# A change to a kernel

A Trainium2 kernel in raw Bass. Each change is traced through the code before it is run; then its result is given, and at the end why.

## The inputs

From the reference program:

~~~python
D_MODEL = 2048
BATCH = 1
SEQ = 256
DEPTH = 1
MEM_LEN = 256
RWKV_HEADS = 16
RWKV_HEAD_DIM = 64
RWKV_WIDTH = RWKV_HEADS * RWKV_HEAD_DIM
ATT_Q_HEADS = 16
ATT_KV_HEADS = 4
ATT_HEAD_DIM = 64
ATT_WIDTH = ATT_Q_HEADS * ATT_HEAD_DIM
ATT_KV_WIDTH = ATT_KV_HEADS * ATT_HEAD_DIM
MIX_WIDTH = RWKV_WIDTH + ATT_WIDTH
WINDOW = 128
BLOCK = 128
DECAY_RANK = 96
ICLR_RANK = 96
VRES_RANK = 64
GATE_RANK = 256
GN_EPS = 64e-5
RWKV_COLS = 3 * RWKV_WIDTH + 2 * DECAY_RANK + 2 * ICLR_RANK + GATE_RANK
IN_COLS = RWKV_COLS + ATT_WIDTH + 2 * ATT_KV_WIDTH
N_BUCKETS = 32
MAX_DISTANCE = 128
XATT_HEADS = 4
XATT_HEAD_DIM = 128
XATT_WIDTH = XATT_HEADS * XATT_HEAD_DIM
N_GROUPS = 4
EXPERTS_PER_GROUP = 8
TOP_K = 2
D_EXPERT = 512
EPS = 1e-6
NEG_INF = -1e30
kernel_name = "hymba_rwkv7_swa_hmoe_encoder"
~~~

The reference program's inputs, by name, type and shape:

~~~text
x: float32 [1, 256, 2048]
mem: float32 [1, 256, 2048]
w_in: float32 [1, 2048, 5248]
shift_prev: float32 [1, 3712]
shift_next: float32 [1, 3712]
decay_w0: float32 [1, 2, 1024]
decay_w2: float32 [1, 2, 96, 1024]
iclr_a0: float32 [1, 2, 1024]
iclr_a2: float32 [1, 2, 96, 1024]
gate_w2: float32 [1, 256, 1024]
vres_v0: float32 [0, 1024]
vres_w1: float32 [0, 1024, 64]
vres_w2: float32 [0, 64, 1024]
k_k: float32 [1, 1024]
k_a: float32 [1, 1024]
r_k: float32 [1, 1024]
ln_x_gain: float32 [1, 1024]
ln_x_bias: float32 [1, 1024]
att_sink: float32 [1, 16]
att_out_gain: float32 [1, 1024]
rel_bias_table: float32 [32, 16]
w_out: float32 [1, 2048, 2048]
norm_mix: float32 [1, 2048]
norm_xatt: float32 [1, 2048]
mem_norm: float32 [1, 2048]
xatt_wq: float32 [1, 2048, 512]
xatt_wk: float32 [1, 2048, 512]
xatt_wv: float32 [1, 2048, 512]
xatt_wo: float32 [1, 512, 2048]
norm_moe: float32 [1, 2048]
router_coarse_w: float32 [1, 2048, 4]
router_coarse_b: float32 [1, 4]
router_fine_w: float32 [1, 2048, 32]
router_fine_b: float32 [1, 4, 8]
expert_w_gate: float32 [1, 4, 8, 2048, 512]
expert_w_up: float32 [1, 4, 8, 2048, 512]
expert_w_down: float32 [1, 4, 8, 512, 2048]
final_norm: float32 [2048]
~~~

## The kernel

This version passes the check below. Parts that the changes do not touch are left out, as marked.

~~~python
import math
from contextlib import ExitStack
import numpy as np
import concourse.bass as bass
from concourse import mybir
F32 = mybir.dt.float32
I32 = mybir.dt.int32
ALU = mybir.AluOpType
ACT = mybir.ActivationFunctionType
AX = mybir.AxisListType
ds = bass.ds
P = 128
D, T, TB = 2048, 256, 2
KD = D // P
C = 1024
CT = C // P
# ... lines 17 to 19 left out
AH = 16
BAND = 3 * P
XH, XD = 4, 128
NE, NG, EPG, F = 32, 4, 8, 512
# ... lines 24 to 28 left out
SLOT = KD * F
ID, BO, MK, SM, SU, ON, IO, TV, LT, HB, TH, IC = 0, 128, 256, 512, 768, 896, 1024, 1088, 1092, 1156, 1157, 1161
# ... lines 31 to 62 left out
class Chain:
# ... lines 64 to 68 left out
    def sync(self):
        self.eng.wait_ge(self.sem, self.base + self.n)
    def link(self, ins):
        self.add(ins)
        self.sync()
    def enter(self, i, per):
        self.before = self.base + self.n
# ... lines 76 to 80 left out
    def leave(self, per, times):
        assert self.n == per, (self.n, per)
        self.base, self.n = self.before + per * times, 0
def encoder(nc, a, out):
    with ExitStack() as ctx:
# ... lines 86 to 89 left out
        ring = sb("ring", [P, 3, SLOT])
        wide = sb("wide", [P, SLOT])
        hnT = wide[:, 0:SLOT // 2].rearrange("p (c t) -> p c t", t=T)
        tokA = sb("tokA", [P, TB, D])
        rest = sb("rest", [P, 40 * T])
        rkv = rest[:, 0:24 * T].rearrange("p (c t) -> p c t", t=T)
# ... lines 96 to 98 left out
        tmp = sb("tmp", [P, 2064])
# ... lines 100 to 105 left out
        ps = ctx.enter_context(nc.psum_tensor("ps", [P, 8, 512], F32))
        ident = cst[:, ID:ID + P]
# ... lines 108 to 118 left out
        raw = tmp[:, 1536:2052].rearrange("p (i t) -> p i t", t=T + 2)
        qT = tokAf[:, 0:2048].rearrange("p (i t) -> p i t", t=T)
        kx = tokAf[:, 2048:3072].rearrange("p (g e t) -> p g e t", g=2, e=2)
        vtok = tokAf[:, 3072:3584].rearrange("p (b n) -> p b n", b=2)
        sht = tokAf[:, 3584:4096].rearrange("p (i t) -> p i t", t=T)
        praw = ring[:, 2, 0:256].rearrange("p (i n) -> p i n", i=2)
        plow = ring[0:2, 2, 256:256 + 4 * DR]
        late = ring[:, 2, :]
        bias = late[:, 0:4 * BAND].rearrange("p (i e j) -> p i e j", i=2, e=2)
        prob = late[:, 1536:2560].rearrange("p (i e j) -> p i e j", i=2, e=2)
        probT = late[:, 2560:3584].rearrange("p (i e b q) -> p i e b q", i=2, e=2, b=2)
# ... lines 130 to 135 left out
        negm = late[:, 5136:5168].rearrange("p (b h) -> p b h", b=2)
        den = late[:, 5168:5200].rearrange("p (b h) -> p b h", b=2)
        skt = late[:, 5200:5232].rearrange("p (b h) -> p b h", b=2)
        sinkb = late[:, 5232:5248]
        yajunk = late[:, 0:2048].rearrange("p (b c) -> p b c", b=2)
        ya = late[:, 5632:7680].rearrange("p (b c) -> p b c", b=2)
        sht_late = late[:, 7680:8192].rearrange("p (i t) -> p i t", t=T)
# ... lines 143 to 160 left out
        ew = tokAf[:, 0:4096].rearrange("p (i t) -> p i t", t=T)
        (KKR, SQ, CS0, CS1, Q0, Q1, QA, E_R0, E_B0, E_A0, E_R1, E_B1, E_A1, KD0, KD1, BON) = range(16)
# ... lines 163 to 205 left out
        wrel = nc.dram_tensor("wrel", (AH, 512), F32)
        h_dram = nc.dram_tensor("h_dram", (T, D), F32)
        FIN = ((0, 0, 0), (0, 0, 1), (0, 1, 0), (0, 1, 1), (1, 0, 0), (1, 0, 1), (1, 1, 0), (1, 1, 1))
# ... lines 209 to 221 stand in the diff
        where = [0, 1, 2] + [(n + 1) % 2 for n in range(3, 11)] + [(n + 1) % 3 for n in range(11, 19)]
        uses = [where[:n + 1].count(where[n]) for n in range(19)]
        static = [where.count(s) for s in range(3)]
        pieces = [8 if n in (3, 4) else 1 for n in range(19)]
        arrived = [16 * sum(pieces[m] for m in range(n + 1) if where[m] == where[n]) for n in range(19)]
        begun = [max(arrived[n] for n in range(19) if where[n] == s) for s in range(3)]
        L_OUT, L_K, L_V, L_Q, L_O = 11, 15, 16, 17, 18
        landed = [sem(f"landed{s}") for s in range(3)]
        used = [sem(f"used{s}") for s in range(3)]
        names = """x_in0 x_in1 first_std first_hn part0 part1 part2 cst_in par_in par_in_pool lora_in rel_in wrel_out bias_in0 bias_in1 x2_in mem_in gain_in route_in
        gathered h_out landed_b up_rest dn_lo dn_hi out_done zeroed prm_tr prm_ok dve_chain dve_chain2 act_chain
        sq_done ln_done std_done rw_nrm rw_vare rw_std hn_done hn_tr hn_ev_a hn_ev_v tile_mm tile_ev tile_sh lora_act
        lora_mm lora_ev v_tr v_ev rel_mm rel_ok sc_mm sc_sum sc_max pr_done pt_tr pt_ev o_mm ya_done ya_sq ya_hn
        ya_tr ya_ev rw_sq rw_n2 rw_bonus_in rw_bon rw_q rw_exp rw_prep rw_n2e rw_y0e rw_gram rw_mask rw_gnow rw_v0 rw_sums rw_pv rw_kv rw_x0
        rw_x0ev rw_pt rw_pte rw_rh rw_tte rw_plus rw_xf rw_xe rw_y0 rw_s rw_se rw_ys rw_yp
        rw_mu rw_dsq rw_var rw_out op_mm op_add xk_mm xk_ev xs_mm xs_max xs_exp xs_p xs_tr xs_trev xo_mm xo_ev
# ... lines 238 to 248 stand in the diff
        PLACE_USES = (3 * NE // 4, 3 * NE // 4, 3 * NE // 4, 3 * NE // 4 - 1)
        OLD = {"w_s": ("sc_sum", 17), "w_step": ("sc_max", 16), "w_t": ("pr_done", 16), "w_s7": ("pt_tr", 16), "w_p1": ("pt_ev", 16)}
# ... lines 251 to 272 left out
        def rows(eng, part, done="par_in"):
# ... lines 274 to 283 left out
            for i, r, src in todo[part::3]:
                dst = plow[r:r + 1] if i == 2 else praw[r:r + src.shape[0], i, 0:src.shape[1]]
                eng.dma_start(dst, src).then_inc(S[done], 16)
        @block.sync
        def _(sp):
# ... lines 289 to 294 left out
            for n in range(19):
                s = where[n]
                src, w = stream[n]
                dst = slot_d(s) if w == D else slot_k(s, w)
# ... lines 299 to 322 left out
            def down(m, e):
                dst = PLACE[m % 4].rearrange("p (h x) -> p h x", h=2)
# ... lines 325 to 328 left out
            def put_ahead(n):
                k0, home = AHEAD[n]
                k1 = AHEAD[n + 1][0] if n + 1 < len(AHEAD) else KD
                sp.dma_start(home, columns("wu", 1)[:, F * k0:F * k1]).then_inc(S["up_rest"], 16)
# ... lines 333 to 363 left out
            sp.wait_ge(used[0], static[0])
# ... lines 365 to 368 left out
            for q in range(4):
                dst = PLACE[3].rearrange("p (k q n) -> p k q n", q=4, n=F)[:, :, q]
                src = a["wg"][1].rearrange("(p k q) n -> p k q n", p=P, q=4)[:, :, q]
                sp.wait_ge(S["xw_mm"], 2 * q + 2)
                if q == 3:
                    sp.wait_ge(S["xs_tr"], XH)
                    put_ahead(2)
                    for b in range(TB):
# ... lines 377 to 384 stand in the diff
            rows_ = a["wd"][1].rearrange("(h p c) n -> p h c n", h=2, p=P)
# ... lines 386 to 434 left out
        def _(pool):
# ... lines 436 to 440 left out
            pool.memset(raw[:, :, T + 1:T + 2], 0.0).then_inc(S["zeroed"], 1)
# ... lines 442 to 445 left out
            pool.wait_ge(used[2], 1)
            for dst, src in ((bucket, a["bucket"]), (relT, a["rel_bias_table"]), (band, a["band"])):
                pool.dma_start(dst, src).then_inc(S["rel_in"], 16)
            pool.dma_start(sinkb, bass.AP(tensor=a["att_sink"].tensor, offset=0, ap=[[0, P], [1, AH]])).then_inc(S["rel_in"], 16)
# ... lines 450 to 462 stand in the diff
                pool.wait_ge(S["rw_mask"], n + 1)
                pool.tensor_tensor(PRN[1][:, n % 4, :, 1, :], GB[:, n % 4, :, 0, :], eye, ALU.add).then_inc(S["rw_plus"], 1)
                if n % 4 == 3:
                    for b in range(TB):
# ... lines 467 to 524 left out
        def stat(n, k):
            return st[:, n * 6 + 2 * k:n * 6 + 2 * k + 2]
        NORMS = [(tokA, tokB, tokB, hnT, P_MIX), (memtok, memjunk, memtok, memT, P_MEM),
# ... lines 528 to 532 left out
        def _(act):
# ... lines 534 to 548 left out
            def std(n, turn_, ready, value, width=D):
                act.wait_ge(S[ready], value)
                A(stat(n, 2), stat(n, 0), ACT.Ln, scale=1.0 / width, bias=eps).then_inc(S["ln_done"], 1)
                act.wait_ge(S["ln_done"], 2 + turn_)
                A(stat(n, 2), stat(n, 2), ACT.Exp, scale=-0.5).then_inc(S["std_done"], 1)
            def turned(n):
                dst, g = NORMS[n][3], NORMS[n][4]
# ... lines 556 to 577 left out
            def tile_raw(m, n, rows_):
                act.wait_ge(S["tile_mm"], m + 1)
                if n >= 2:
                    act.wait_ge(S["tile_sh"], n - 1)
                A(raw[0:rows_, n % 2, 1:T + 1], ps[0:rows_, m % 2, 0:T], ACT.Copy).then_inc(S["tile_ev"], 1)
# ... lines 583 to 591 left out
            act.wait_ge(S["tile_sh"], 5)
# ... lines 593 to 595 left out
            for m in range(6, 18):
                act.wait_ge(S["tile_mm"], m)
                src = ps[:, (m - 1) % 2, 0:T]
                if m < 8:
                    A(kx[0:64, m - 6, 0, :], src[0:64], ACT.Copy)
                    A(kx[64:128, m - 6, 1, :], src[64:128], ACT.Copy).then_inc(S["tile_ev"], 1)
                elif m < 10:
                    A(vtok[:, m - 8, :], src, ACT.Copy).then_inc(S["tile_ev"], 1)
                else:
                    A(qT[:, m - 10, :], src, ACT.Copy).then_inc(S["tile_ev"], 1)
# ... lines 606 to 608 left out
            log_and_exp()
            def pt_out(i):
# ... lines 611 to 617 stand in the diff
                for e in range(2):
                    h = 8 * (jq // 4) + jq % 4 + 4 * e
                    ins = A(prob[:, i % 2, e, :], prob[:, i % 2, e, :], ACT.Exp, bias=negm[:, qb, h:h + 1],
                            accum_out=den[:, qb, h:h + 1])
                ins.then_inc(S["pr_done"], 1)
            gam = exps[:, 0:8]
            def exponential(p, n, now=False):
                if n == 0:
                    act.wait_ge(S["rw_q"], p + 1)
                if n == 3 and not now:
                    act.wait_ge(S["rw_gnow"], p)
                if n == 0 and not now:
                    act.wait_ge(S["rw_prep"], p)
                if n in (3, 7):
                    q = slice(0, 3) if n == 3 else slice(5, 8)
                    A(gam[:, q], exps[:, 16:19] if n == 3 else exps[:, 28:31], ACT.Exp, scale=-C0).then_inc(S["rw_exp"], 1)
# ... lines 634 to 636 left out
            def key_norm(p):
                act.wait_ge(S["rw_n2e"], p + 1)
                A(ew[:, SQ], ew[:, SQ], ACT.Ln).then_inc(S["rw_nrm"], 1)
                act.wait_ge(S["rw_nrm"], 2 * p + 1)
                A(ew[:, SQ], ew[:, SQ], ACT.Exp, scale=-0.5).then_inc(S["rw_nrm"], 1)
            def head_std(p):
                act.wait_ge(S["rw_vare"], p + 1)
# ... lines 644 to 651 stand in the diff
                    exp_scores(j)
                if j == 17:
                    act.wait_ge(S["sc_sum"], 17)
                    A(skt, skt, ACT.Exp).then_inc(S["ya_sq"], 1)
                if j == 18:
# ... lines 657 to 672 stand in the diff
                    for n in range(8):
                        exponential(1, n)
                for g in range(4):
                    act.wait_ge(S["rw_x0"], 4 * p + g + 1)
                    A(XB[:, g], ps[:, 2 * g:2 * g + 2, 0:P], ACT.Copy)
                    A(NB[:, g, 0:P], ps[:, 2 * g, P:T], ACT.Copy).then_inc(S["rw_x0ev"], 1)
# ... lines 679 to 853 left out
        def _(dve):
# ... lines 855 to 857 left out
            def normed(n):
                src, _, dst, _, _ = NORMS[n]
# ... lines 860 to 867 left out
            def turned(n):
                dst, g = NORMS[n][3], NORMS[n][4]
# ... lines 870 to 892 left out
            def shift(m, n, dst, col, rows_, scratch):
                dve.wait_ge(S["tile_ev"], m + 1)
                r, o = raw[0:rows_, n % 2], scratch[0:rows_, n % 2]
                dc.link(V.tensor_scalar(o, r[:, 1:T + 1], dprm[0:rows_, col:col + 1], None, ALU.mult))
                dc.link(V.scalar_tensor_tensor(o, r[:, 0:T], prm[0:rows_, P_SP + col:P_SP + col + 1], o, ALU.mult, ALU.add))
                V.scalar_tensor_tensor(dst, r[:, 2:T + 2], prm[0:rows_, P_SN + col:P_SN + col + 1], o, ALU.mult, ALU.add).then_inc(S["tile_sh"], 1)
# ... lines 899 to 902 left out
            V.tensor_tensor(relw, ps[0:AH, 2, :], band, ALU.add).then_inc(S["rel_ok"], 1)
            def o_out(i):
                jq, qb = i // 2, i % 2
# ... lines 906 to 912 stand in the diff
                hs = slice(h, h + 5, 4)
                if qb == 0:
                    dve.wait_ge(S[f"bias_in{jq % 2}"], 16 * (jq // 2 + 1))
                dve.wait_ge(S["sc_mm"], i + 1)
                if i >= 2:
                    dve.wait_ge(S["pt_tr"], i - 1)
# ... lines 919 to 950 stand in the diff
                return prm[:, ds(p + base, 1)]
# ... lines 952 to 956 left out
            def keys(p):
                dc.link(V.tensor_scalar(ew[:, KKR], tile_of(rkv, p + 8), of(P_KK, p), None, ALU.mult))
                V.tensor_tensor(ew[:, SQ], ew[:, KKR], ew[:, KKR], ALU.mult).then_inc(S["rw_sq"], 1)
            def sums(p, z):
                dc.add(V.tensor_tensor_scan(ew[:, CS0 + z], cst[:, SM:SM + T], tile_of(sw[:, z], p), 0.0, ALU.mult, ALU.add))
            def middles():
                dc.sync()
                for z in range(2):
                    dc.add(V.tensor_scalar(th[:, 4 * z:4 * z + 4], ew[:, CS0 + z, CH - 1::CH], 0.5, None, ALU.mult))
            def about():
                dc.sync()
                for z in range(2):
                    thb = th[:, 4 * z:4 * z + 4].unsqueeze(2).broadcast_to([P, NCH, CH])
                    q = ew[:, (Q0, CS1)[z]].rearrange("p (c t) -> p c t", c=NCH)
                    dc.add(V.tensor_tensor(q, ew[:, CS0 + z].rearrange("p (c t) -> p c t", c=NCH), thb, ALU.subtract))
                dc.add(V.tensor_tensor(exps[:, 16:19], th[:, 0:3], th[:, 1:4], ALU.add))
                dc.add(V.tensor_tensor(exps[:, 28:31], th[:, 4:7], th[:, 5:8], ALU.add))
            def before(p):
                dc.sync()
                dc.add(V.tensor_tensor(ew[:, QA], ew[:, Q0], tile_of(sw[:, 0], p), ALU.subtract))
                V.tensor_tensor(ew[:, Q1], tile_of(sw[:, 1], p), ew[:, CS1], ALU.subtract).then_inc(S["rw_q"], 1)
            def scaled_keys(p, part):
                dc.sync()
                for z in range(2):
                    if part == 0:
                        dc.add(V.tensor_scalar(ew[:, KD0 + z], tile_of(aa[:, z], p), of(P_KA, p), dprm[:, ds(p + 30, 1)], ALU.mult, ALU.add))
                    else:
                        dc.add(V.tensor_tensor(ew[:, KD0 + z], ew[:, KD0 + z], tile_of(rkv, p + 8), ALU.mult))
            def bonus_terms(p):
                dc.sync()
                dc.link(V.tensor_tensor(ew[:, BON], ew[:, KD0], ew[:, KD1], ALU.add))
                V.scalar_tensor_tensor(ew[:, BON], ew[:, BON], of(P_RK, p), tile_of(rkv, p), ALU.mult, ALU.mult).then_inc(S["rw_bonus_in"], 1)
            def square_sums(src):
                V.tensor_scalar(ew[:, SQ], src, 1e-24, None, ALU.max).then_inc(S["rw_n2e"], 1)
            def bonus(p, src):
                dc.add(V.tensor_tensor(ew[:, BON], src, tile_of(rkv, p + 16), ALU.mult))
            def key_norms(p):
                dve.wait_ge(S["rw_nrm"], 2 * p + 2)
            def unit_keys():
                dc.sync()
                dc.add(V.tensor_tensor(ew[:, KKR], ew[:, KKR], ew[:, SQ], ALU.mult))
            def products_ar(p, z):
                dve.wait_ge(S["rw_exp"], 2 * p + z + 1)
                dc.sync()
                er, ea = (E_R0, E_A0) if z == 0 else (E_R1, E_A1)
                dc.add(V.scalar_tensor_tensor(AR[:, z, 0, :], ew[:, KKR], -1.0, ew[:, ea], ALU.mult, ALU.mult))
                dc.add(V.tensor_tensor(AR[:, z, 1, :], tile_of(rkv, p), ew[:, er], ALU.mult))
            def products_bk(p, z, signal=True):
                eb = E_B0 if z == 0 else E_B1
                dc.add(V.tensor_tensor(BT[:, z, :], ew[:, KKR], ew[:, eb], ALU.mult))
                dc.link(V.tensor_tensor(KT[:, z, :], ew[:, KD0 + z], ew[:, eb], ALU.mult))
                ins = V.tensor_tensor(BT[:, z, :], BT[:, z, :], tile_of(aa[:, z], p), ALU.mult)
                if z == 1 and signal:
                    ins.then_inc(S["rw_prep"], 1)
                else:
                    dc.link(ins)
            def products_out(z):
                gb = gam[:, 4 * z:4 * z + 4].unsqueeze(2).broadcast_to([P, NCH, CH])
                for m, src in ((0, BT), (1, KT)):
                    ins = V.tensor_tensor(BKh[:, m, z, :].rearrange("p (c t) -> p c t", c=NCH),
                                          src[:, z, :].rearrange("p (c t) -> p c t", c=NCH), gb, ALU.mult)
                    dc.add(ins)
# ... lines 1019 to 1034 left out
            def quotients(p):
                dve.wait_ge(S["rw_exp"], 2 * p)
                for z in range(2):
                    sums(p, z)
                middles()
                about()
                before(p)
# ... lines 1042 to 1060 left out
            def pair_(p, first, last, next_):
# ... lines 1062 to 1108 left out
                if not last:
                    dve.wait_ge(S["rw_prep"], p + 2)
# ... lines 1111 to 1113 left out
                    V.tensor_copy(gam_now, gam).then_inc(S["rw_gnow"], 1)
                dc.sync()
                dve.wait_ge(S["rw_y0e"], p + 1)
# ... lines 1117 to 1160 stand in the diff
                dc.enter(i, PER)
                pair_(i + 1, False, False, True)
                dc.leave(PER, CT - 3)
# ... lines 1164 to 1175 left out
            V.tensor_tensor(W_S2[:, CT - 1], W_S1[:, CT - 1], W_A11[:, CT - 1], ALU.subtract).then_inc(S["w_s7"], 1)
            V.tensor_tensor(W_S3[:, CT - 1], W_A11[:, CT - 1], W_S3[:, CT - 1], ALU.subtract).then_inc(S["w_s7"], 1)
            dve.wait_ge(*later("w_s7", 2))
            V.tensor_tensor(W_S4[:, CT - 1], W_A12[:, CT - 1], W_S2[:, CT - 1], ALU.subtract).then_inc(S["w_s7"], 1)
            def w_op(dst, x, y):
                dve.wait_ge(S["op_add"], w_ops[0])
                w_ops[0] += 1
                ins = V.tensor_copy(dst, x) if y is None else V.tensor_tensor(dst, x, y, ALU.add)
                ins.then_inc(S["op_add"], 1)
            def product(i):
                return ps[:, i, 0:T]
            def w_add(n, b, j, x):
# ... lines 1188 to 1195 stand in the diff
                if n == 0:
                    made(n, 1)
# ... lines 1198 to 1285 left out
            V.tensor_tensor(wr, wr, gains, ALU.mult).then_inc(S["r_wr"], 1)
# ... lines 1287 to 1361 left out
            dc.link(V.tensor_reduce(cnt[:, 5:6], cnt[:, 0:4], AX.X, ALU.add))
            V.tensor_scalar(nblk[:], cnt[:, 5:6], 0.0, None, ALU.add).then_inc(S["r_cntv"], 1)
            def picked(duo):
                dve.wait_ge(S["r_pick"], duo + 1)
# ... lines 1366 to 1372 stand in the diff
            dc.sync()
            dc.link(V.tensor_tensor(w1, w1, pg, ALU.mult))
            dc.link(V.reciprocal(w1, w1))
            dc.link(V.tensor_tensor(w1, w1, stat(3, 2).unsqueeze(2), ALU.mult))
# ... lines 1377 to 1480 left out
        def _(pe):
            mm = nc.tensor.matmul
            tr = nc.tensor.transpose
# ... lines 1484 to 1497 left out
            def landing(n):
                pe.wait_ge(landed[where[n]], arrived[n])
# ... lines 1500 to 1525 left out
            def tile(m, w):
                rows_ = w(0)
                if m >= 2:
                    pe.wait_ge(S["tile_ev"], m - 1)
                for k in range(KD):
                    lhs = w(1, k)
                    if m == 0 and k in (0, 4, 8):
                        pe.wait_ge(S[f"part{k // 4}"], 16)
                    if m == 0 and k == 12:
                        landing(0)
                    if m == 0 and k % 2 == 0:
                        pe.wait_ge(S[("hn_ev_v", "hn_ev_a")[k // 2 % 2]], k // 4 + 1)
                    ins = mm(ps[0:rows_, m % 2, 0:T], lhs, hnT[:, k, :], start=k == 0, stop=k == KD - 1)
                ins.then_inc(S["tile_mm"], 1)
            def cols(s, w, o, n, step=1):
                view = slot_k(s, w)
                return lambda *x: n if x[0] == 0 else view[:, x[1], o:o + (n - 1) * step + 1:step]
            def leave(s, m):
                pe.wait_ge(S["tile_mm"], m)
                pe.sem_inc(used[s], 1)
# ... lines 1546 to 1570 left out
            for b in range(TB):
                pe.wait_ge(S["tile_ev"], 6 + b)
                for k in range(KD):
                    ins = mm(ps[:, 1 - b, 0:T], hnT[:, k, P * b:P * b + P], slot_k(2)[:, k, T:2 * T], start=k == 0, stop=k == KD - 1)
                ins.then_inc(S["tile_mm"], 1)
            leave(2, 9)
            for i in range(CT):
# ... lines 1578 to 1583 left out
                if i == 0:
                    pe.wait_ge(S["rel_in"], 64)
                    mm(ps[0:AH, 2, :], relT, bucket, start=True, stop=True).then_inc(S["rel_mm"], 1)
                else:
                    lora_up(i - 1)
# ... lines 1589 to 1638 stand in the diff
                for b in range(TB):
# ... lines 1640 to 1652 stand in the diff
            for n in range(4):
                v_turn(n)
            def half_of(c):
                return slice(CH * c, CH * c + CH)
            def pair_(p, first, last):
                pe.wait_ge(S["rw_prep"], p + 1)
                for g in range(4):
                    z, b = g // 2, g % 2
                    if g == 0 and first:
                        pe.wait_ge(S["tile_ev"], 41)
# ... lines 1663 to 1832 left out
            def product(n, i, lhs, rhs, ks=range(CT), ends=True):
# ... lines 1834 to 1837 left out
                if ks[-1] == CT - 1:
                    ins.then_inc(S["op_mm"], 1)
# ... lines 1840 to 1844 left out
            def combined_products(n, s1, s2, s3, a22):
# ... lines 1846 to 1850 left out
                product(n, 7, s3, W_B12(n))
                pe.wait_ge(*later("w_t", 4 * n + 3))
# ... lines 1853 to 1859 stand in the diff
                    pe.wait_ge(S["hn_done"], 2)
# ... lines 1861 to 1870 left out
            mm(ps[:, 7, T:2 * T], ones2, DSQ, start=True, stop=True).then_inc(S["rw_var"], 1)
# ... lines 1872 to 1968 left out
            def row_turn(n):
# ... lines 1970 to 1975 left out
                for i in range(4):
                    o = F * (n // 2) + P * i
                    bank = TR_BANK[n] + (n == 7 and i >= 2)
                    ins = tr(ps[:, bank, P * i:P * i + P], tokA[:, b, o:o + P], ident)
                ins.then_inc(S["r_tr"], 1)
            def row_logits(n):
# ... lines 1982 to 1988 stand in the diff
                    ins = mm(ps[:, 6 + b, 0:NR], hnT[:, k, P * b:P * b + P], wr[:, k, :], start=k == 0, stop=k == KD - 1)
# ... lines 1990 to 2046 left out
            def half(x, k):
# ... lines 2048 to 2237 left out
~~~

## The check

Each version is built for the chip and then run in the instruction-level simulator with its race detector on. The run must end, and the outputs must be finite and agree with the reference within bounds. A version can fail by a data race, a semaphore race, a deadlock, NaN or inf, wrong values, a read of memory that it has not written, or a refusal by the build. The simulator fills memory that was never written with NaN and refuses most reads of bytes that still belong to an earlier tile. The race detector takes semaphore waits and drains, with what follows from them, as order. Queue order serves between TensorE's matmuls and transposes, except in the row-tile case below; on another engine it does not order a compute instruction's write after an earlier compute instruction's read, whatever the distance. It also counts as data races, when nothing orders them, two engines on one PSUM bank and 32-partition quadrant, reads included; two matmuls from different row tiles of one tiling mode into one bank and quadrant; and two Pool instructions in which different Q7 cores both read or both write the same 16 partitions, the cores being counted from each operand's start partition. A wait on an engine's compute instruction covers its earlier compute instructions. Most reads of SBUF or PSUM bytes last written under another tensor's name are refused, padding included.

## Change 1, to the kernel above

~~~diff
--- before.py
+++ after.py
@@ -209,13 +209,16 @@
         COMB_BANK = ((0, 2), (3, 1), (0, 2), (3, 1))
         PREV_BANK = ((2, 3), (5, 7), (2, 3), (5, 7))
         LAST_BANK = ((6, 7), (0, 2), (3, 1), (4, 5))
+        BLOCK = (0, 2, 4, 5, 3, 1)
+        TILE = [4 * n + c for n in BLOCK for c in (2, 3, 0, 1)]
+        NB_ = len(BLOCK)
         w_in = a["w_in"].rearrange("(k p) n -> p k n", p=P)
         w_out = a["w_out"].rearrange("(k p) n -> p k n", p=P)
         RC = 3 * C
         RA = RC + 640
         stream = [(w_in[:, :, RC:RC + 384], 384), (w_in[:, :, RC + 384:RC + 640], 256), (w_in[:, :, RA + C:RA + C + F], F)]
         stream += [(w_in[:, :, RA + F * n:RA + F * n + F], F) for n in range(2)]
-        stream += [(w_in[:, :, F * n:F * n + F], F) for n in range(6)]
+        stream += [(w_in[:, :, F * n:F * n + F], F) for n in BLOCK]
         stream += [(w_out[:, :, F * n:F * n + F], F) for n in range(4)]
         stream += [(a[n].rearrange("(k p) n -> p k n", p=P), F) for n in ("xatt_wk", "xatt_wv", "xatt_wq")]
         stream += [(a["xatt_wo"].rearrange("(k p) n -> p k n", p=P), D)]
@@ -238,11 +241,21 @@
         xw_mm xw_add r_wr r_rows r_tr r_ev r_evv r_mm r_m r_pos r_posok r_oh r_ohv r_tab r_tabok r_cnt r_cntv
         m_gate m_sil m_up m_hg m_tr m_xe m_htr m_hT m_dn m_ya m_yv r_oht r_ohtok r_vals r_pick fin_a row_sum comb added w_part gate_rest fin_o pool_step""".split()
         S = {n: sem(n) for n in names}
-        W_ADDS, W_EACH = 48, 12
-        W_BASE = (0, 12, 24, 36, 48, 56, 64)
+        P_ADDS, P_SUMS = 10, 3
+        W_MADE = 7 * NB_
+        W_BASE = tuple(P_ADDS * NB_ + n for n in (0, 12, 24, 36, 48, 56, 64))
+        W_ADDS = W_BASE[4]
         def quarter(i, j):
             return lambda n: slot_k(where[L_OUT + n])[:, CT * i:CT * i + CT, T * j:T * j + T]
         W_B11, W_B12, W_B21, W_B22 = quarter(0, 0), quarter(0, 1), quarter(1, 0), quarter(1, 1)
+        X_A11, X_A12, X_S3, X_A22 = hnT[:, 0:CT, 0:P], hnT[:, CT:KD, 0:P], hnT[:, 0:CT, P:T], hnT[:, CT:KD, P:T]
+        X_S1 = tmp[:, 0:C].rearrange("p (k t) -> p k t", t=P)
+        X_S2 = late[:, 3584:3584 + C].rearrange("p (k t) -> p k t", t=P)
+        X_S4 = (tmp[:, C:C + F].rearrange("p (k t) -> p k t", t=P), late[:, 4608:4608 + F].rearrange("p (k t) -> p k t", t=P))
+        X_U = late[:, 5248:5248 + T].rearrange("p (c t) -> p c t", t=P)
+        P_BANK = {1: 0, 2: 1, 3: 3, 5: 5, 7: 0, 6: 1, 4: 3}
+        S["p_sums"], S["p_t4"] = S["r_wr"], S["r_oh"]
+        P_SUMMED = 4 + P_SUMS * NB_
         PLACE = (ring[:, 2, :], ring[:, 0, :], rest[:, 0:SLOT], ring[:, 1, :])
         PLACE_SEM = (landed[2], landed[0], S["landed_b"], landed[1])
         PLACE_BASE = (begun[2], begun[0], 0, begun[1])
@@ -377,8 +390,9 @@
                         sp.wait_ge(S["r_rows"], 7 + b)
                         sp.dma_start(hv[:, b], tokB[:, b]).then_inc(S["h_out"], 16)
                 sp.dma_start(dst, src).then_inc(S["gate_rest"] if q < 3 else PLACE_SEM[3], 16)
+            sp.wait_ge(S["h_out"], 16 + 16 * TB)
+            put_ahead(4)
             sp.wait_ge(S["gathered"], 16)
-            put_ahead(4)
             put_ahead(3)
             sp.wait_ge(S["r_cntv"], 1)
             blocks = sp.value_load(nblk[0:1, 0:1], min_val=1, max_val=T // CAP)
@@ -450,13 +464,21 @@
             pool.wait_ge(S["rel_ok"], 1)
             pool.dma_start(wrel.ap(), relw).then_inc(S["wrel_out"], 16)
             pool.wait_ge(S["wrel_out"], 16)
+            def fourth_sum(i):
+                pool.wait_ge(S["p_sums"], 4 + P_SUMS * i + 3)
+                pool.tensor_tensor(W_B21(i - NB_), W_B21(i - NB_), W_B22(i - NB_), ALU.subtract).then_inc(S["p_t4"], 1)
             for jq in range(8):
                 if jq >= 2:
                     pool.wait_ge(S["sc_sum"], 2 * jq - 2)
                 toep = bass.AP(tensor=wrel, offset=512 * (8 * (jq // 4) + jq % 4), ap=[[1, P], [4 * 512, 2], [1, BAND]])
                 pool.dma_start(bias[:, jq % 2], toep).then_inc(S[f"bias_in{jq % 2}"], 16)
+                if jq in (2, 4, 6):
+                    fourth_sum(jq // 2 - 1)
+            for i in range(3, NB_):
+                fourth_sum(i)
             pool.wait_ge(S["ya_done"], 18)
             pool.wait_ge(S["ya_sq"], 3)
+            pool.wait_ge(S["op_add"], P_ADDS * NB_)
             pool.memset(late[:, 3072:5632], 0.0).then_inc(S["zeroed"], 1)
             eye = cst[:, IC:IC + CH].unsqueeze(1).broadcast_to([P, 2, CH])
             for n in range(4 * CT):
@@ -611,7 +633,7 @@
                 act.wait_ge(S["pt_tr"], i + 1)
                 if i >= 2:
                     act.wait_ge(S["o_mm"], i - 1)
-                A(probT[:, i % 2].rearrange("p e b q -> p (e b q)"), ps[:, 6 + i % 2, :], ACT.Copy).then_inc(S["pt_ev"], 1)
+                A(probT[:, i % 2].rearrange("p e b q -> p (e b q)"), ps[:, 6, :], ACT.Copy).then_inc(S["pt_ev"], 1)
             def exp_scores(i):
                 jq, qb = i // 2, i % 2
                 act.wait_ge(S["sc_max"], i + 1)
@@ -644,8 +666,11 @@
                 A(VAR, VAR, ACT.Ln).then_inc(S["rw_std"], 1)
                 act.wait_ge(S["rw_std"], 2 * p + 1)
                 A(VAR, VAR, ACT.Exp, scale=-0.5).then_inc(S["rw_std"], 1)
-            for j in range(24):
-                tile_raw(17 + j, 5 + j, P)
+            def turned_raw(s):
+                act.wait_ge(S["tile_mm"], 19 + s // 2 * 2)
+                act.wait_ge(S["tile_sh"], 4 + s)
+                A(raw[:, (5 + s) % 2, 1:T + 1], ps[:, 7, T * (s % 2):T * (s % 2) + T], ACT.Copy).then_inc(S["tile_ev"], 1)
+            def attention_step(j):
                 if 1 <= j <= 16:
                     pt_out(j - 1)
                 if j < 16:
@@ -657,16 +682,26 @@
                     act.wait_ge(S["ya_done"], 18)
                     for b in range(TB):
                         A(yajunk[:, b, :], ya[:, b, :], ACT.Square, accum_out=stat(4, 0)[:, b:b + 1]).then_inc(S["ya_sq"], 1)
-                if j == 20:
+                if j == 19:
+                    std(4, 1, "ya_sq", 3, C)
                     for n in range(8):
                         exponential(0, n, now=True)
-                    std(4, 1, "ya_sq", 3, C)
-                if j == 21:
+                if j == 20:
                     key_norm(0)
+            for i in range(NB_):
+                if i:
+                    turned_raw(4 * i - 2)
+                    turned_raw(4 * i - 1)
+                for j in range(4 * i, 4 * i + 4):
+                    attention_step(j)
+                turned_raw(4 * i)
+                turned_raw(4 * i + 1)
             for c in range(CT):
                 act.wait_ge(S["ya_tr"], c // 2 * 2 + 2)
                 A(yaT[:, c, :], ps[:, 2 + c // 2, T * (c % 2):T * (c % 2) + T], ACT.Copy,
                   scale=prm[:, P_AG + c:P_AG + c + 1]).then_inc(S["ya_ev"], 1)
+            turned_raw(4 * NB_ - 2)
+            turned_raw(4 * NB_ - 1)
             def pair_(p, first, last, next_):
                 if first:
                     act.wait_ge(S["zeroed"], 4)
@@ -906,7 +941,7 @@
                 h = 8 * (jq // 4) + jq % 4
                 dve.wait_ge(S["o_mm"], i + 1)
                 dst = ya[:, qb, :].rearrange("p (h n) -> p h n", n=64)[:, h:h + 5:4, :]
-                V.tensor_copy(dst, ps[:, 2 + i % 2, 0:P].rearrange("p (e n) -> p e n", e=2)).then_inc(S["ya_done"], 1)
+                V.tensor_copy(dst, ps[:, 2, 0:P].rearrange("p (e n) -> p e n", e=2)).then_inc(S["ya_done"], 1)
             def biased(i):
                 jq, qb = i // 2, i % 2
                 h = 8 * (jq // 4) + jq % 4
@@ -919,32 +954,78 @@
                 pr = prob[:, i % 2]
                 last = BAND - 1 - (P if qb == 0 else 0)
                 keys = slice(last, last - T if last >= T else None, -1)
-                V.scalar_tensor_tensor(pr, ps[:, 4 + i % 2, :].rearrange("p (e j) -> p e j", e=2), 0.125,
+                V.scalar_tensor_tensor(pr, ps[:, 4, :].rearrange("p (e j) -> p e j", e=2), 0.125,
                                        bias[:, jq % 2, :, keys], ALU.mult, ALU.add).then_inc(S["sc_sum"], 1)
                 dve.wait_ge(S["sc_sum"], i + 1)
                 dc.link(V.tensor_reduce(negm[:, qb, hs], pr, AX.X, ALU.max))
                 dc.link(V.tensor_tensor(negm[:, qb, hs], negm[:, qb, hs], sinkb[:, hs], ALU.max))
                 V.tensor_scalar(negm[:, qb, hs], negm[:, qb, hs], -1.0, None, ALU.mult).then_inc(S["sc_max"], 1)
-            def projected(j):
-                shift(17 + j, 5 + j, rkv[:, j, :], j, P, sht if j < 17 else sht_late)
-            dve.wait_ge(S["lora_ev"], CT)
-            dve.wait_ge(S["rel_in"], 64)
-            for j in range(18):
-                projected(j)
-                if j >= 2:
-                    o_out(j - 2)
-                if j < 16:
-                    biased(j)
-            dve.wait_ge(S["sc_max"], 16)
-            V.tensor_tensor(skt, negm, sinkb.unsqueeze(1).broadcast_to([P, 2, AH]), ALU.add).then_inc(S["sc_sum"], 1)
-            projected(18)
-            dve.wait_ge(S["ya_sq"], 1)
-            dc.link(V.tensor_tensor(den, den, skt, ALU.add))
-            dc.link(V.reciprocal(den, den))
-            dve.wait_ge(S["ya_done"], 16)
-            for b in range(TB):
-                y4 = ya[:, b, :].rearrange("p (h n) -> p h n", n=64)
-                V.tensor_tensor(y4, y4, den[:, b, :].unsqueeze(2).broadcast_to([P, AH, 64]), ALU.mult).then_inc(S["ya_done"], 1)
+            def projected(s):
+                shift(17 + s, 5 + s, rkv[:, TILE[s], :], TILE[s], P, sht if s < 16 else sht_late)
+            def normalised():
+                dve.wait_ge(S["ya_sq"], 1)
+                dc.link(V.tensor_tensor(den, den, skt, ALU.add))
+                dc.link(V.reciprocal(den, den))
+                dve.wait_ge(S["ya_done"], 16)
+                for b in range(TB):
+                    y4 = ya[:, b, :].rearrange("p (h n) -> p h n", n=64)
+                    V.tensor_tensor(y4, y4, den[:, b, :].unsqueeze(2).broadcast_to([P, AH, 64]), ALU.mult).then_inc(S["ya_done"], 1)
+            def row_sums():
+                dve.wait_ge(S["lora_ev"], CT)
+                dve.wait_ge(S["wrel_out"], 16)
+                V.tensor_tensor(X_S1, X_S3, X_A22, ALU.add).then_inc(S["p_sums"], 1)
+                dve.wait_ge(S["p_sums"], 1)
+                V.tensor_tensor(X_S2, X_S1, X_A11, ALU.subtract).then_inc(S["p_sums"], 1)
+                dve.wait_ge(S["p_sums"], 2)
+                for h, half in enumerate(X_S4):
+                    ks = slice(4 * h, 4 * h + 4)
+                    ins = V.tensor_tensor(half, X_A12[:, ks], X_S2[:, ks], ALU.subtract)
+                ins.then_inc(S["p_sums"], 1)
+                dve.wait_ge(S["tile_mm"], 17)
+                dve.wait_ge(S["p_sums"], 3)
+                V.tensor_tensor(X_S3, X_A11, X_S3, ALU.subtract).then_inc(S["p_sums"], 1)
+            def p_sum(i, m):
+                n = i - NB_
+                dve.wait_ge(S["p_sums"], 3 + P_SUMS * i + m)
+                x, y, z = ((W_B11, W_B12, W_B11), (W_B12, W_B22, W_B12), (W_B22, W_B22, W_B11))[m - 1]
+                V.tensor_tensor(x(n), y(n), z(n), ALU.subtract).then_inc(S["p_sums"], 1)
+            p_ops = [0]
+            def p_op(dst, x, y=None):
+                dve.wait_ge(S["op_add"], p_ops[0])
+                p_ops[0] += 1
+                ins = V.tensor_copy(dst, x) if y is None else V.tensor_tensor(dst, x, y, ALU.add)
+                ins.then_inc(S["op_add"], 1)
+            def projection_block(i):
+                t0 = 4 * BLOCK[i]
+                def rows_at(b, h):
+                    return rkv[:, t0 + 2 * h:t0 + 2 * h + 2, P * b:P * b + P]
+                def made_product(count, q):
+                    dve.wait_ge(S["op_mm"], 7 * i + count)
+                    return ps[:, P_BANK[q], 0:T].rearrange("p (c t) -> p c t", t=P)
+                dve.wait_ge(landed[where[5 + i]], arrived[5 + i])
+                p_op(X_U, made_product(1, 1))
+                p_sum(i, 1)
+                if i:
+                    projected(4 * i - 2)
+                    projected(4 * i - 1)
+                attention_step(4 * i)
+                p_op(rows_at(0, 0), X_U, made_product(2, 2))
+                p_sum(i, 2)
+                p_op(rows_at(0, 1), made_product(3, 3))
+                p_sum(i, 3)
+                attention_step(4 * i + 1)
+                five = made_product(4, 5)
+                p_op(rows_at(0, 1), rows_at(0, 1), five)
+                p_op(rows_at(1, 1), five)
+                attention_step(4 * i + 2)
+                p_op(X_U, X_U, made_product(6, 6))
+                p_op(rows_at(0, 1), rows_at(0, 1), X_U)
+                p_op(X_U, X_U, made_product(6, 7))
+                p_op(rows_at(1, 1), rows_at(1, 1), X_U)
+                p_op(rows_at(1, 0), X_U, made_product(7, 4))
+                attention_step(4 * i + 3)
+                projected(4 * i)
+                projected(4 * i + 1)
             gam, gam_now = exps[:, 0:8], exps[:, 8:16]
             th = exps[:, 20:28]
             def of(base, p):
@@ -1117,44 +1198,59 @@
                 dve.wait_ge(S["rw_ys"], 6 * p + 6)
                 dc.link(V.tensor_tensor(Yp[:, CH:T], Yp[:, CH:T], ps[:, 5, T + CH:2 * T], ALU.add))
                 V.tensor_tensor(Yp[:, 0:T - CH], Yp[:, 0:T - CH], ps[:, 7, T:2 * T - CH], ALU.add).then_inc(S["rw_yp"], 1)
-            projected(19)
-            keys(0)
-            for z in range(2):
-                sums(0, z)
-            middles()
-            about()
-            before(0)
-            projected(20)
-            dve.wait_ge(S["std_done"], 1)
-            for b in range(TB):
-                V.tensor_scalar(ya[:, b, :], ya[:, b, :], stat(4, 2)[:, b:b + 1], None, ALU.mult).then_inc(S["ya_hn"], 1)
-            projected(21)
-            dve.wait_ge(S["rw_n2"], 1)
-            square_sums(ps[:, 7, 0:T])
-            for part in range(2):
-                scaled_keys(0, part)
-            bonus_terms(0)
-            projected(22)
-            key_norms(0)
-            unit_keys()
-            for z in range(2):
-                products_ar(0, z)
-                products_bk(0, z, signal=False)
-            dc.sync()
-            V.tensor_copy(gam_now, gam).then_inc(S["rw_gnow"], 1)
-            dve.wait_ge(S["rw_gnow"], 1)
-            for z in range(2):
-                products_out(z)
-            dve.wait_ge(S["rw_bon"], 1)
-            bonus(0, ps[:, 7, 0:T])
-            dc.sync()
-            dve.sem_inc(S["rw_prep"], 1)
-            projected(23)
+            def attention_step(j):
+                if 2 <= j <= 17:
+                    o_out(j - 2)
+                if j < 16:
+                    biased(j)
+                if j == 17:
+                    dve.wait_ge(S["sc_max"], 16)
+                    V.tensor_tensor(skt, negm, sinkb.unsqueeze(1).broadcast_to([P, 2, AH]), ALU.add).then_inc(S["sc_sum"], 1)
+                if j == 18:
+                    normalised()
+                    keys(0)
+                    for z in range(2):
+                        sums(0, z)
+                    middles()
+                    about()
+                    before(0)
+                if j == 19:
+                    dve.wait_ge(S["std_done"], 1)
+                    for b in range(TB):
+                        V.tensor_scalar(ya[:, b, :], ya[:, b, :], stat(4, 2)[:, b:b + 1], None, ALU.mult).then_inc(S["ya_hn"], 1)
+                if j == 20:
+                    dve.wait_ge(S["rw_n2"], 1)
+                    square_sums(ps[:, 6, 0:T])
+                    for part in range(2):
+                        scaled_keys(0, part)
+                    bonus_terms(0)
+                if j == 21:
+                    key_norms(0)
+                    unit_keys()
+                    for z in range(2):
+                        products_ar(0, z)
+                        products_bk(0, z, signal=False)
+                    dc.sync()
+                    V.tensor_copy(gam_now, gam).then_inc(S["rw_gnow"], 1)
+                    dve.wait_ge(S["rw_gnow"], 1)
+                    for z in range(2):
+                        products_out(z)
+                if j == 22:
+                    dve.wait_ge(S["rw_bon"], 1)
+                    bonus(0, ps[:, 6, 0:T])
+                    dc.sync()
+                    dve.sem_inc(S["rw_prep"], 1)
+                    keys(1)
+                    quotients(1)
+            dve.wait_ge(S["rel_in"], 64)
+            row_sums()
+            for i in range(NB_):
+                projection_block(i)
+            projected(4 * NB_ - 2)
+            projected(4 * NB_ - 1)
             for n in range(4):
                 dve.wait_ge(S["v_tr"], n + 1)
                 V.tensor_copy(Vtok[:, n % 2, F * (n // 2):F * (n // 2) + F], ps[:, 6 + n % 2, :]).then_inc(S["v_ev"], 1)
-            keys(1)
-            quotients(1)
             pair_(0, True, False, True)
             PER = 41
             with dve.Fori(0, CT - 3) as i:
@@ -1188,8 +1284,8 @@
                 o = F * n + T * j
                 w_op(tokA[:, b, o:o + T], tokA[:, b, o:o + T], x)
             def made(n, count):
-                dve.wait_ge(S["op_mm"], 7 * n + count)
-            w_ops = [0]
+                dve.wait_ge(S["op_mm"], W_MADE + 7 * n + count)
+            w_ops = [P_ADDS * NB_]
             dve.wait_ge(S["x2_in"], 16)
             for n in range(4):
                 dve.wait_ge(landed[where[L_OUT + n]], arrived[L_OUT + n])
@@ -1366,7 +1462,7 @@
                 dve.wait_ge(S["m_tr"], 4 * duo + 1)
                 V.tensor_scalar(sidx[:], ps[:, 7, 0:1], BIG, None, ALU.add).then_inc(S["r_cnt"], 1)
             picked(0)
-            dve.wait_ge(S["r_oh"], 1)
+            dve.wait_ge(S["r_oh"], NB_ + 1)
             pg, w1, w2, ex = rs(78, 1), rs(74, 1), rs(76, 1), rs(108, 1)
             dc.add(V.tensor_reduce(pg, ce, AX.X, ALU.add))
             dc.add(V.tensor_scalar(w1, ex, 1.0, None, ALU.add))
@@ -1589,50 +1685,99 @@
             lora_up(CT - 1)
             def scores(i):
                 jq, qb = i // 2, i % 2
-                if i >= 2:
-                    pe.wait_ge(S["sc_sum"], i - 1)
-                mm(ps[:, 4 + i % 2, :], qT[:, jq, P * qb:P * qb + P], kx[:, jq // 4].rearrange("p e t -> p (e t)"), start=True, stop=True).then_inc(S["sc_mm"], 1)
+                if i >= 1:
+                    pe.wait_ge(S["sc_sum"], i)
+                mm(ps[:, 4, :], qT[:, jq, P * qb:P * qb + P], kx[:, jq // 4].rearrange("p e t -> p (e t)"), start=True, stop=True).then_inc(S["sc_mm"], 1)
             def turn_p(i):
                 pe.wait_ge(S["pr_done"], i + 1)
-                if i >= 2:
-                    pe.wait_ge(S["pt_ev"], i - 1)
+                if i >= 1:
+                    pe.wait_ge(S["pt_ev"], i)
                 for e in range(2):
                     for b in range(TB):
                         o = P * (2 * e + b)
-                        ins = tr(ps[:, 6 + i % 2, o:o + P], prob[:, i % 2, e, P * b:P * b + P], ident)
+                        ins = tr(ps[:, 6, o:o + P], prob[:, i % 2, e, P * b:P * b + P], ident)
                 ins.then_inc(S["pt_tr"], 1)
             def values(i):
                 G = i // 8
                 pe.wait_ge(S["pt_ev"], i + 1)
-                if i >= 2:
-                    pe.wait_ge(S["ya_done"], i - 1)
+                if i >= 1:
+                    pe.wait_ge(S["ya_done"], i)
                 for e in range(2):
                     for b in range(TB):
-                        ins = mm(ps[:, 2 + i % 2, 64 * e:64 * e + 64], probT[:, i % 2, e, b, :],
+                        ins = mm(ps[:, 2, 64 * e:64 * e + 64], probT[:, i % 2, e, b, :],
                                  vtok[:, b, 64 * (2 * G + e):64 * (2 * G + e) + 64], start=b == 0, stop=b == 1)
                 ins.then_inc(S["o_mm"], 1)
             ones2 = cst[:, BO:BO + P]
-            for j in range(24):
-                n = 5 + j // 4
-                if j % 4 == 0:
-                    landing(n)
-                tile(17 + j, cols(where[n], F, P * (j % 4), P))
-                if j % 4 == 3:
-                    leave(where[n], 18 + j)
-                if j == 0:
-                    pe.wait_ge(S["lora_ev"], CT)
+            def attention_step(j):
                 if 2 <= j <= 17:
                     values(j - 2)
                 if 1 <= j <= 16:
                     turn_p(j - 1)
                 if j < 16:
                     scores(j)
-                if j == 20:
+                if j == 19:
                     pe.wait_ge(S["rw_sq"], 1)
-                    mm(ps[:, 7, 0:T], ones2, ew[:, SQ], start=True, stop=True).then_inc(S["rw_n2"], 1)
-                if j == 22:
+                    mm(ps[:, 6, 0:T], ones2, ew[:, SQ], start=True, stop=True).then_inc(S["rw_n2"], 1)
+                if j == 21:
                     pe.wait_ge(S["rw_bonus_in"], 1)
-                    mm(ps[:, 7, 0:T], ones2, ew[:, BON], start=True, stop=True).then_inc(S["rw_bon"], 1)
+                    mm(ps[:, 6, 0:T], ones2, ew[:, BON], start=True, stop=True).then_inc(S["rw_bon"], 1)
+            def turn_tile(s):
+                pe.wait_ge(S["op_add"], P_ADDS * (s // 4) + (9 if s % 4 < 2 else 10))
+                pe.wait_ge(S["tile_ev"], 17 + s // 2 * 2)
+                for b in range(TB):
+                    o = T * (s % 2) + P * b
+                    ins = tr(ps[:, 7, o:o + P], rkv[:, TILE[s], P * b:P * b + P], ident)
+                ins.then_inc(S["tile_mm"], 1)
+            def ready(i, q):
+                done, sums = P_ADDS * i, 4 + P_SUMS * i
+                if q == 1:
+                    if i == 0:
+                        pe.wait_ge(S["tile_ev"], 17)
+                    else:
+                        pe.wait_ge(S["op_add"], done - 2)
+                if q == 3:
+                    if i == 0:
+                        pe.wait_ge(S["p_sums"], 3)
+                    else:
+                        pe.wait_ge(S["op_add"], done)
+                if q == 5:
+                    pe.wait_ge(S["p_sums"], sums + 1)
+                if q == 7:
+                    pe.wait_ge(S["p_sums"], sums + 2)
+                    pe.wait_ge(S["op_add"], done + 1)
+                if q == 6:
+                    pe.wait_ge(S["p_sums"], sums + 3)
+                    pe.wait_ge(S["op_add"], done + 2)
+                if q == 4:
+                    pe.wait_ge(S["p_t4"], i + 1)
+                    pe.wait_ge(S["op_add"], done + 3)
+            def x_part(q, k):
+                if q == 3:
+                    return X_S4[k // 4][:, k % 4]
+                return {1: X_A11, 2: X_A12, 5: X_S1, 7: X_S3, 6: X_S2, 4: X_A22}[q][:, k]
+            W_PART = {1: W_B11, 2: W_B21, 3: W_B22, 5: W_B11, 7: W_B12, 6: W_B22, 4: W_B21}
+            ORDER = (1, 2, 3, 5, 7, 6, 4)
+            for i in range(NB_):
+                landing(5 + i)
+                for step in range(7 * CT):
+                    q, k = ORDER[step // CT], step % CT
+                    if k == 0:
+                        ready(i, q)
+                    ins = mm(ps[:, P_BANK[q], 0:T], x_part(q, k), W_PART[q](i - NB_)[:, k], start=k == 0, stop=k == CT - 1)
+                    if k == CT - 1:
+                        ins.then_inc(S["op_mm"], 1)
+                    if step == CT - 1 and i:
+                        turn_tile(4 * i - 2)
+                        turn_tile(4 * i - 1)
+                    if step == 13 and i == 0:
+                        pe.wait_ge(S["lora_ev"], CT)
+                    if step % 14 == 13:
+                        attention_step(4 * i + step // 14)
+                turn_tile(4 * i)
+                turn_tile(4 * i + 1)
+                pe.wait_ge(S["op_mm"], 7 * i + 7)
+                pe.sem_inc(used[where[5 + i]], 1)
+            pe.wait_ge(S["op_add"], P_ADDS * NB_)
             pe.wait_ge(S["ya_done"], 18)
             pe.wait_ge(S["ya_hn"], 2)
             for c in range(CT):
@@ -1640,13 +1785,16 @@
                     o = T * (c % 2) + P * b
                     ins = tr(ps[:, 2 + c // 2, o:o + P], ya[:, b, P * c:P * c + P], ident)
                 ins.then_inc(S["ya_tr"], 1)
+            turn_tile(4 * NB_ - 2)
+            turn_tile(4 * NB_ - 1)
             def v_turn(n):
                 b = n % 2
                 if n < 2:
                     pe.wait_ge(S["rw_prep"], 1)
+                    pe.wait_ge(S["tile_ev"], 41)
                 else:
                     pe.wait_ge(S["v_ev"], n - 1)
-                    pe.wait_ge(S["tile_sh"], 29)
+                    pe.wait_ge(S["tile_sh"], 21)
                 for c in range(4):
                     ins = tr(ps[:, 6 + b, P * c:P * c + P], rkv[:, 16 + 4 * (n // 2) + c, P * b:P * b + P], ident)
                 ins.then_inc(S["v_tr"], 1)
@@ -1853,7 +2001,7 @@
                 product(n, 6, s2, W_B22(n))
                 pe.wait_ge(*later("w_t", 4 * n + 4))
                 product(n, 4, a22, W_B21(n))
-                pe.wait_ge(S["op_mm"], 7 * n + 7)
+                pe.wait_ge(S["op_mm"], W_MADE + 7 * n + 7)
                 pe.sem_inc(used[where[L_OUT + n]], 1)
             def memory_turn(r):
                 if r == 0:
@@ -1982,7 +2130,7 @@
                 b = n % 2
                 pe.wait_ge(S["r_ev"], n + 1)
                 if n == 0:
-                    pe.wait_ge(S["r_wr"], 1)
+                    pe.wait_ge(S["r_wr"], P_SUMMED + 1)
                 if n == 7:
                     pe.wait_ge(S["r_evv"], 1)
                 for k in range(4 * (n // 2), 4 * (n // 2) + 4):
~~~

### Trace

1. The diff, in order.
- Constants: `BLOCK`, `TILE`, `NB_ = 6`; stream 5..10 is loaded in `BLOCK` order.
- Counters: `P_ADDS = 10`, `W_MADE = 42`, `W_BASE` raised by 60. `X_*` views lie in `hnT`, `tmp` and `late`. `P_BANK` uses banks 0, 1, 3, 5. `p_sums` aliases `r_wr` and `p_t4` aliases `r_oh`.
- SP: `put_ahead(4)` now waits on `h_out` 48.
- Pool: `fourth_sum`, and a memset wait on `op_add`.
- ACT: `pt_out` reads bank 6; `turned_raw` reads bank 7; new step order.
- DVE: single attention banks, `row_sums`, `p_sum`, `p_op`, new schedule; `keys(1)` and `quotients(1)` earlier; later thresholds raised.
- PE: single banks 2, 4, 6; seven products per block; `turn_tile`; new `v_turn` waits; later thresholds raised.

2. Is the algebra right? `row_sums` gives S1 = A21+A22, S2 = S1-A11, S4 = A12-S2, S3 = A11-A21. `p_sum` gives B11 := B12-B11 = T1, B12 := B22-B12 = T3, B22 := B22-T1 = T2. Pool gives B21 := B21-T2. DVE forms C11 = P1+P2, C12 = P3+P5+(P1+P6), C22 = P5+P1+P6+P7, C21 = P1+P6+P7+A22(B21-T2). All four match the Winograd form, the last sign included. A product is token-major [128, 256], stored by `rows_at` as two 128-column chunks; `turn_tile` transposes each back to column-major. `TILE` uses c order 2, 3, 0, 1, so h=1 comes first, complete at op 9; h=0 completes at op 10. `turn_tile` waits 9 and 10.

3. Weight overwrites. T1 is written after `made_product(1, 1)`, so P1 has read B11. T2 is written after `op_mm` 7i+3, so P3 has read B22. Pool waits `4 + P_SUMS*i + 3`, which follows DVE's `op_mm` 7i+2 wait, so P2 has read B21. `p_sum` waits 3+3i+m: block 0 waits 4, 5, 6; block 5 waits 19, 20, 21. Readers wait sums+1, +2, +3 and `p_t4` i+1. `W_B21(i - NB_)` gives `L_OUT+i-6 = 5+i`, the right slot. Landing is waited on by PE and DVE; Pool gets it through `p_sums`. `sem_inc(used)` follows `op_mm` 7i+7, itself behind every sum, so reloads are ordered.

4. PSUM. Bank 0: P1 is read by op 1 and P7 waits done+1; P7 is read by op 8 and the next P1 waits 10i-2, which is 10(i-1)+8. Bank 1: P2 at op 2, P6 waits done+2; the next P2 follows op 6. Bank 3: P3 at op 3, P4 waits done+3; the next P3 waits 10i. Bank 5: ops 4 and 5 precede that wait. For i=0, `tile_ev` 17 covers banks 0 and 1. The lora wait at step 13 precedes bank 3 at step 16 and bank 4. Score, transpose and value banks wait for i evacuations instead of i-1, which fits one bank each. The Trainium skill's PSUM page forbids sharing a bank and quadrant between engines; these waits keep them apart.

5. Bank 6 is also used by `rw_n2`. Could `pt_out(15)` still be reading it? PE's `values(15)` waited `pt_ev` 16 first. The `rw_bon` product waits `rw_bonus_in`, after DVE's read; `v_turn(0)` waits `rw_prep`, after DVE's second read. Bank 7: `turn_tile(s)` waits `tile_ev` 17+2(s//2), and `turned_raw` waits for both of a pair. `v_turn(1)` waits `tile_ev` 41. Clean.

6. raw and shift. `turned_raw(s)` waits `tile_sh` 4+s, freeing n=3+s of the same parity. `shift` overwrites the token-major tile only after `tile_ev` 18+s, which follows both transposes. `v_turn` n>=2 reads tiles 20..23, block index 3, s=12..15, count 5+16 = 21. Tiles 16..19 are s=8..11, before `rw_prep`. Totals still reach 41 and 29.

7. Deadlock, block 0: PE step 24 needs `p_sums` 5 after P1; step 32 needs 6, after DVE's `attention_step(0)`, whose scores PE issued at step 13; step 40 needs 7 after P3; step 48 needs Pool. Pool reaches `fourth_sum(0)` at jq=2 after `sc_sum` 2, from `biased(1)`, whose scores were issued after step 27. Block 2: jq=6 waits `sc_sum` 10, from step 9. jq=7 waits 12, met in block 2. Bias for step 6 waits `sc_sum` 4, met at step 3. Block 5: DVE step 20 needs `rw_n2`, issued at PE step 19; step 22 needs `rw_bon` from PE step 21. ACT's pair 4i-2 needs the turn at PE step 7 of block i and `projected(4i-4)`, ended in block i-1. No cycle appears. At the tail PE issues `ya_tr` and then the last turns, in ACT's order.

8. Scratch. S1 and half of S4 fill `tmp` 0:1536, just below `raw`. S2 and the other half fill `late` 3584:5120, between `probT` and `negm`; DVE waits `lora_ev` and `wrel_out` first, the latter covering the relative-bias readers in sequence. `X_U` is 5248:5504, between `sinkb` and `ya`. S3 overwrites `hnT` after `tile_mm` 17 and `p_sums` 3. The memset of 3072:5632 waits `op_add` 60, behind the last S2 read. The layouts of `AR`, `BT`, `yaT` and other hidden views are left out.

9. `ew` covers `qT`, `kx`, `vtok` and `sht`. First writes come at step 18, after `o_mm` 16, so PE reads have ended. KD1 and BON overlap `sht`, last used by `projected(15)` in block 4; they are written in block 5 after chained waits, and s>=16 uses `sht_late`. `keys(1)` follows `dc.sync` and the `rw_bon` read; `quotients(1)` waits `rw_exp` 2.

10. Shared counters. `r_wr` reaches 4+18 = 22, then 23, equal to `P_SUMMED + 1`. `r_oh` is 6, then 7. `op_add` resumes at 60 and `op_mm` at 42 in the printed waits. Other users of these are left out.

11. `put_ahead(4)` waits `h_out` 48, while two printed stores give 32. The third increment and the home of piece 4 are in left-out lines; no printed line shows a fault.

12. DVE operands: every `p_op` takes at most one PSUM tensor, starts at partition 0 and is fp32. Pool's new operation is SBUF only.

13. No fault follows from the printed lines. The riskiest new access is the in-place overwrite of weight quarters under PE reads, closed by the `op_mm` waits in `made_product` and by `p_t4`. The remaining risk is the early `put_ahead(4)` and hidden overlays. The forecast is a pass.

Verdict before the run: it passes the check (chance of passing: 73 in 100).

### Result

The version passed the check. It also gave the right result on a Trainium2 chip.

## Why change 1 passed

A near version failed with a data race:

~~~text
RaceCondition: Single-core race (core 0)
WRITE(ring) without proper synchronization with prior op READ(ring) which is PE instruction #975, but this WRITE is only synchronized with PE instructions through #957.
Prior Instruction I-5535 :  PE Matmult wait:S[op_add]>=52 out=[dt.float32@ps_set+512:[[4096, 128], [1, 256]]] in=[dt.float32@ring_set+12544:[[24576, 128], [1, 256]], dt.float32@ring_set+19968:[[24576, 128], [1, 128]]] start_tensor_calc=True stop_tensor_calc=False tile_size=(128, 128) tile_position=(0, 0) 
Current Instruction I-591 :  PL Memset wait:S[ya_sq]>=3 out=[dt.float32@ring_set+19456:[[24576, 128], [1, 2560]]] mode=Const constant=0  update:S[zeroed]++1
~~~

From that version to this one:

~~~diff
--- before.py
+++ after.py
@@ -479,4 +479,5 @@
             pool.wait_ge(S["ya_done"], 18)
             pool.wait_ge(S["ya_sq"], 3)
+            pool.wait_ge(S["op_add"], P_ADDS * NB_)
             pool.memset(late[:, 3072:5632], 0.0).then_inc(S["zeroed"], 1)
             eye = cst[:, IC:IC + CH].unsqueeze(1).broadcast_to([P, 2, CH])
~~~

The weak place is Pool's `pool.memset(late[:, 3072:5632], 0.0)`. The change puts new operands inside that range: `X_S2` at 3584:4608, the second half of `X_S4` at 4608:5120 and `X_U` at 5248:5504. All three are still read in block 5: the half of `X_S4` by product 3, `X_S2` by product 6, and `X_U` by the block's last DVE operation.

The waits for `ya_done` 18 and `ya_sq` 3 do not cover block 5's reads. Both counts are reached around attention step 18, which belongs to block 4.

The message names the pair. The memset writes from ring_set+19456, which is 16384 + 3072. The matmul reads ring_set+19968, which is 16384 + 3584, the first column group of `X_S2`. Its wait `S[op_add]>=52` is `done + 2` for block 5 and its output is bank 1, so it is product 6 of the last block. The near version let Pool zero S2 before that read.

`pool.wait_ge(S["op_add"], P_ADDS * NB_)` waits for 60. DVE's sixtieth operation runs after `op_mm` 42, the last product, and a wait on a PE compute instruction covers its earlier ones. It is also the last read of `X_U`. The memset therefore follows every read of the new buffers.

The deciding rule, that waits and what follows from them are the order between engines, comes from the printed check; the message applies it.

The trace in hindsight. The forecast was right. Step 8 decided it: it placed S2 and half of S4 at `late` 3584:5120 and `X_U` at 5248:5504, and closed the memset with `op_add` 60. Step 13 ranked the weight-quarter overwrite as riskiest, and those waits hold too. Step 8's claim about the relative-bias readers, the unprinted layouts, step 10's other counter users and step 11's third `h_out` increment and home of piece 4 rested on left-out lines. The pass settles these doubts for the checker. The right result on a Trainium2 chip supports this version only; the near version on a chip is not run.

To carry over. When a change places longer-lived operands in a scratch range, check every later clear of that range on another engine: its waits must cover the last read of the new operands, beyond the old tenants' reads.
